# A change to a kernel

A Trainium2 kernel in Tile. Each change is traced through the code before it is run; then its result is given, and at the end why.

## The inputs

From the reference program:

~~~python
D_MODEL = 1024
BATCH = 1
SEQ = 1024
DEPTH = 1
N_Q_HEADS = 8
N_KV_HEADS = 2
HEAD_DIM = 64
WINDOW = 128
ATTN_BLOCK = WINDOW
ROPE_THETA = 10000.0
MLSTM_HEADS = 4
MLSTM_HEAD_DIM = 128
MLSTM_CHUNK = 64
CONV_WIDTH = 4
D_FF = -(-8 * D_MODEL // (3 * 256)) * 256
NORM_EPS = 1e-6
ATTN_Q_WIDTH = N_Q_HEADS * HEAD_DIM
ATTN_KV_WIDTH = N_KV_HEADS * HEAD_DIM
MLSTM_WIDTH = MLSTM_HEADS * MLSTM_HEAD_DIM
IN_SPLIT_SIZES = (ATTN_Q_WIDTH, ATTN_KV_WIDTH, ATTN_KV_WIDTH,
                  MLSTM_WIDTH, MLSTM_WIDTH, MLSTM_WIDTH, MLSTM_WIDTH,
                  MLSTM_HEADS, MLSTM_HEADS, D_MODEL, D_MODEL)
IN_WIDTH = sum(IN_SPLIT_SIZES)
RET_HEADS = 8
DSA_HEADS = 8
RET_WIDTH = RET_HEADS * HEAD_DIM
DSA_WIDTH = DSA_HEADS * HEAD_DIM
MIX_WIDTH = RET_WIDTH + DSA_WIDTH
IDX_HEADS = 8
IDX_DIM = 64
TOPK_MAX = 256
RET_CHUNK = 128
Q_BLOCK = 128
D_FF_2 = 2816
CONV_WIDTH_2 = 3
EPS = 1e-6
_drawn_inputs = setup_inputs
def setup_inputs(seed=0):
    out = dict(first_inputs(seed))
    for name, value in second_inputs(seed + 1).items():
        if name != "x":
            out[name + "_2"] = value
    return out
def setup_inputs(seed=0):
    import zlib
    import numpy as np
    out = dict(_drawn_inputs(seed))
    spreads = {}
    factors = {'conv_b': 8.0,
     'attn_sinks': 7.722,
     'mix_norm_post_2': 4.027,
     'ffn_norm_pre_2': 3.753,
     'ffn_norm_post_2': 5.511,
     'conv_b_2': 7.57}
    for name, (base, spread) in spreads.items():
        noise = np.random.default_rng([zlib.crc32(name.encode()), seed]).standard_normal(out[name].shape)
        drawn = base * np.exp(spread * noise) if base else spread * noise
        out[name] = __import__('jax').numpy.asarray(drawn.astype(out[name].dtype))
    for name, factor in factors.items():
        out[name] = (out[name] * factor).astype(out[name].dtype)
    return out
~~~

## The kernel

This version passes the check below. Parts that the changes do not touch are left out, as marked.

~~~python
import itertools
import math
from contextlib import ExitStack
import numpy as np
import concourse.bass as bass
from concourse import mybir
F32 = mybir.dt.float32
F32R = mybir.dt.float32r
BF16 = mybir.dt.bfloat16
I32 = mybir.dt.int32
AF = mybir.ActivationFunctionType
ALU = mybir.AluOpType
AX = mybir.AxisListType
P = 128
S = 1024
D = 1024
NT = S // P
KT = D // P
NF = 22
EPS = 1e-6
HALF = 512
R_BADA, R_GPREM, R_GPOSTM, R_GPREF, R_GPOSTF = 0, 6, 7, 8, 9
R_MPRE2, R_MPOST2, R_FPRE2, R_FPOST2 = 10, 11, 12, 13
C_CONV2W, C_CONV2B = 0, 3 * 2 * NF
C_CONVW = C_CONV2B + 2 * NF
# ... lines 26 to 29 left out
NCOLS = C_BADA + 16
# ... lines 31 to 48 left out
class Steps:
    def __init__(self):
        self.now, self.due, self.quota = 0, {}, 0.0
    def at(self, lag, fn, early=False):
        self.due.setdefault((self.now + lag, early), []).append(fn)
    def run(self, early=False):
        for fn in self.due.pop((self.now, early), []):
            fn()
class Builder:
    def __init__(self, tc, I, out, dbg=None):
        self.tc, self.nc, self.I, self.out, self.dbg = tc, tc.nc, I, out, dbg or {}
    def pool(self, es, name, bufs=1, space=None):
        kw = dict(name=name, bufs=bufs, reuse_waits="tile")
        if space is not None:
            kw["space"] = space
        return es.enter_context(self.tc.tile_pool(**kw))
    def setup(self, es):
        nc = self.nc
        self.big = self.pool(es, "big", 3)
        self.wp = self.pool(es, "wp")
        self.cp = self.pool(es, "cp")
        self.rows = self.pool(es, "rows", 3)
        self.psp = es.enter_context(self.tc.tile_pool(name="psp", bufs=8, space=bass.MemoryType.PSUM))
        self.dram = es.enter_context(self.tc.tile_pool(name="dram", bufs=1, space=bass.MemoryType.DRAM))
        self.ident = self.cp.tile([P, P], F32, name="ident")
        nc.sync.dma_start(self.ident, self.I["ident"])
        self.cols = self.cp.tile([P, NCOLS], F32, name="cols")
# ... lines 76 to 84 left out
    def ps(self):
        return self.psp.tile([P, 512], F32, tag="pa", bufs=3, name="pa")
    def pd(self):
        return self.psp.tile([P, 512], F32, tag="pd", bufs=4, name="pd")
    def bigtile(self, shape, dt):
        return self.big.tile(shape, dt, tag="big", name="big")
    def mm3(self, ps, lh, ll, rh, rl, start, stop):
        mm = self.nc.tensor.matmul
        mm(ps, lh, rh, start=start, stop=False)
        mm(ps, lh, rl, start=False, stop=False)
        mm(ps, ll, rh, start=False, stop=stop)
    def row(self, src):
        t = self.rows.tile([P, D], F32, tag="row", name="row")
        self.nc.sync.dma_start(t, src.partition_broadcast(P))
        return t
    def rstd(self, pool, ssum, n, width, eps=EPS):
        nc = self.nc
        v = pool.tile([P, width], F32, tag="rs_v", bufs=8, name="rs_v")
        nc.vector.tensor_scalar(v, ssum, 1.0 / n, eps, op0=ALU.mult, op1=ALU.add)
        r = pool.tile([P, width], F32, tag="rs_r", bufs=8, name="rs_r")
        nc.gpsimd.tensor_tensor(out=r, in0=v, in1=self.mhalf[:, :width], op=ALU.pow)
        return r
    def transpose_split(self, x, tbl, big, kt0, nkt):
        nc = self.nc
        for g in range(0, nkt, 4):
            ps = self.ps()
            for k in range(4):
                nc.tensor.transpose(ps[:, k * P : (k + 1) * P], x[:, (g + k) * P : (g + k + 1) * P], self.ident)
            src = ps.rearrange("p (k t) -> p k t", k=4)
# ... lines 114 to 126 stand in the diff
            steps.at(math.ceil(lag), fn, early=lag != int(lag))
        def run(slots):
            for slot in slots:
                steps.run(early=True)
# ... lines 131 to 146 stand in the diff
                nc.vector.scalar_tensor_tensor(x, y, r, x, op0=ALU.mult, op1=ALU.add)
# ... lines 148 to 159 stand in the diff
            if tb % 4 == 0:
# ... lines 161 to 167 stand in the diff
            square(ps[:, :256], sss[:, tb, u : u + 1])
        def proj(u, tb):
            def slot():
                part(u, tb, self.tok_major(bigs, tb, *W["o", u], 256))
                if u == 3:
# ... lines 173 to 249 stand in the diff
                self.mm3(ps, hidden[f][:, 0, tok], hidden[f][:, 1, tok], w[0][:, cw], w[1][:, cw], n == 0, n == len(fs) - 1)
            a = acc[0][:, tb, c * 512 : (c + 1) * 512]
            if gs[0] == 0:
                nc.vector.tensor_copy(a, ps)
            else:
                nc.vector.tensor_add(a, a, ps)
# ... lines 256 to 286 stand in the diff
                nc.sync.dma_start(xs[:, tb, :], x_mid[tb * P : (tb + 1) * P, :])
            halves = [slice(c * 512, (c + 1) * 512) for c in range(2)]
            ready = []
            def store(tb, y, r, parts):
                x = xs[:, tb, :]
# ... lines 292 to 322 stand in the diff
            if c:
                end(tb)
        def second(tb):
            both(g[1:], tb)
            end(tb)
        n = 4
        slots = [lambda tb=tb: both(g[:1], tb) for tb in range(n, NT)]
        slots += [lambda tb=tb, c=c: merged(tb, c) for tb in range(n) for c in range(2)]
        lead = [lambda tb=tb: fn(tb, self.tok_major(nxt, tb, *W[unit], 256)) for tb in range(NT)]
        k = len(slots)
        slots += [lambda tb=tb: second(tb) for tb in range(n, NT)]
        for i in range(3):
            slots.insert(k + 2 + 2 * i, lead[i])
        slots += lead[3:]
        at = {0: lambda: fetch("dn", G - 1, (1, 2, 2, 3)),
              5: lambda: fetch(*unit, (k - 5, k - 5, k - 4, k - 4), lo_engine=lambda i: nc.vector if i % 2 else nc.gpsimd),
# ... lines 339 to 344 stand in the diff
        tile = lambda: self.rows.tile([P, D], F32, tag="row", name="row")
        g = (R_GPOSTM, None, R_GPREF, R_GPOSTF)[j]
        c0 = D * (2 + j)
        acc = tile()
        nc.gpsimd.memset(acc, 0.0)
        nc.sync.dma_start(acc[0:1, :], self.I["b_ada"][:, c0 : c0 + D])
        raws = []
        for k in range(KT + 1):
            if k < KT:
                raws.append(tile())
                nc.sync.dma_start(raws[k], self.I["w_ada"][k * P : (k + 1) * P, c0 : c0 + D])
            if k:
                nc.vector.scalar_tensor_tensor(acc, raws[k - 1], self.ccol[:, k - 1 : k], acc, op0=ALU.mult, op1=ALU.add)
                yield
        if g is not None:
            gv = tile()
            nc.sync.dma_start(gv[0:1, :], self.I["rowvecs"][g : g + 1, :])
        for c in range(2):
            cs = slice(c * 512, (c + 1) * 512)
            ps = self.pd()
            nc.tensor.matmul(ps, self.ones, acc[:, cs], start=True, stop=True)
            if g is None:
                nc.vector.tensor_copy(acc[0:1, cs], ps[0:1, :])
            else:
                nc.vector.scalar_tensor_tensor(acc[0:1, cs], ps[0:1, :], 1.0 if j == 2 else 0.0, gv[0:1, cs], op0=ALU.add, op1=ALU.mult)
            yield
        nc.sync.dma_start(self.modrow[j : j + 1, :], acc[0:1, :])
    def first_unit(self, steps, pool, gp):
        nc, I = self.nc, self.I
        xs = self.bigtile([P, NT, D], F32)
        xt = self.bigtile([P, KT, S], F32)
        ss = pool.tile([P, NT], F32, name="n1_ss")
# ... lines 377 to 380 left out
        for tb in range(NT):
# ... lines 382 to 401 left out
        for _ in range(4):
            load()
        def stat(tb):
            junk = pool.tile([P, D], BF16, tag="junk", bufs=1, name="junk")
# ... lines 406 to 409 left out
        def scale(tb):
            nc.vector.tensor_scalar(xs[:, tb, :], xs[:, tb, :], ss[:, tb : tb + 1], None, op0=ALU.mult)
        def turn(tb):
            for g in range(2):
# ... lines 414 to 417 left out
                dst, src = xt[:, g * 4 : g * 4 + 4, tb * P : (tb + 1) * P], ps.rearrange("p (k t) -> p k t", k=4)
# ... lines 419 to 426 left out
        for _ in range(4):
            steps.run(early=True)
            steps.now += 1
        bigs = [self.bigtile([P, 2, KT, HALF], F32R) for _ in range(2)]
        sums = self.ps().rearrange("p (s i j n) -> p s i j n", s=4, i=2, j=2)
        pss = [self.pd() if tb < 4 else self.psp.tile([P, 512], F32, tag="py", bufs=1, name="py") if tb == 4 else self.ps() for tb in range(NT - 1)]
# ... lines 433 to 460 left out
        def product(tb, k, ps):
            h, c, tok = tb // 4, slice(k * 264, (k + 1) * 264), slice(tb % 4 * P, (tb % 4 + 1) * P)
            self.mm3(ps[:, :264], bigs[h][:, 0, k, tok], bigs[h][:, 1, k, tok], w[0][:, c], w[1][:, c], k == 0, k == KT - 1)
# ... lines 464 to 481 left out
        def last():
            ps = self.ps()
            for k in range(KT):
                product(NT - 1, k, ps)
            return ps
        return bigs, pss, last, w2
    def tok_major(self, bigs, tb, wh, wl, n):
        big, tok = bigs[tb // 4], slice(tb % 4 * P, (tb % 4 + 1) * P)
        ps = self.pd()
# ... lines 491 to 494 left out
    def weights_later(self, steps, src, lags, n=2048, lo_engine=None, dst=None, hi_engine=None):
        nc = self.nc
        raw = self.wp.tile([P, n], F32, tag="raw", bufs=1, name="raw")
# ... lines 498 to 511 left out
        for i, lag in enumerate(lags):
# ... lines 513 to 515 left out
        return self.mx.tile([P, 256], F32, tag="t1k", bufs=self.rings[0], name=name)
    def t2k(self, name, dt=F32):
        return self.mx.tile([P, 512], dt, tag="t2k", bufs=self.rings[1], name=name)
# ... lines 519 to 541 left out
        for h, dst in enumerate(dsts):
# ... lines 543 to 546 left out
        st = self.t2k("qs", F32R)
# ... lines 548 to 552 left out
    def stack_heads(self, st, dst, dve=False):
        nc = self.nc
        ps = self.ps()
# ... lines 556 to 577 left out
        for scale in (4096.0, 1.0):
# ... lines 579 to 585 left out
        cs = self.rows.tile([P, 2, NT, 64], F32, tag="row", name="cs1")
# ... lines 587 to 625 left out
            def turn():
                it["qt"] = self.t2k("qt", F32R)
                self.stack_heads(it["q"], it["qt"])
# ... lines 629 to 651 left out
            def scale():
                den = it["den"]
                nc.vector.reciprocal(den, den)
                for a in range(2):
                    s = it["s"][a][:, : 2 * n].rearrange("p (j t) -> p j t", j=2)
                    nc.gpsimd.tensor_tensor(out=s, in0=s, in1=den[:, 2 * a : 2 * a + 2, None].to_broadcast([P, 2, n]), op=ALU.mult)
# ... lines 658 to 676 left out
            def finish():
                yt = self.t1k("yt")
                nc.scalar.activation(yt, it["y"][:, :256], AF.Copy)
                nc.sync.dma_start(self.ya[:, 2 * g : 2 * g + 2, tb * P : (tb + 1) * P], yt.rearrange("p (j t) -> p j t", j=2))
# ... lines 681 to 691 left out
        rows = self.bigtile([P, 8, S], F32)
        ig, f, e, b, m, t5 = (rows[0:H, i, :] for i in range(6))
        for kind, dst in enumerate((ig, f)):
# ... lines 695 to 702 left out
        nc.scalar.activation(e, e, AF.Exp, scale=-1.0)
# ... lines 704 to 709 left out
        nc.scalar.activation(e, e, AF.Ln, bias=1.0)
# ... lines 711 to 758 left out
        ps = self.ps()
# ... lines 760 to 772 left out
            raw = self.mx.tile([P, 3 + HALF], F32, tag="craw", bufs=2, name="craw")
# ... lines 774 to 786 left out
        st = {"qk": qk, "tho": tho}
# ... lines 788 to 900 left out
        self.nc.scalar.activation(tg, ps, AF.Tanh, scale=0.5)
# ... lines 902 to 904 left out
        raw = self.rows.tile([P, S], F32, tag="row", name="yraw")
# ... lines 906 to 911 left out
        def fetch(j, h):
            f, tok = 2 * u + j, slice(h * HALF, (h + 1) * HALF)
            ts[j, h] = []
            for b in range(2):
                tg = self.mx.tile([P, HALF], F32, tag=f"mtg{b}", bufs=3 - b, name="mtg")
                nc.sync.dma_start(tg, (self.tga, self.tgm)[b][:, f, tok])
                ts[j, h].append(tg)
# ... lines 919 to 945 left out
        steps = Steps()
        seq = [("qa", 0), ("qa", 1)]
# ... lines 948 to 951 left out
        def tick(body, pace=1.0):
# ... lines 953 to 990 left out
                                def body():
                                    ps = self.pd()
                                    tok = slice(h * HALF, (h + 1) * HALF)
                                    for k in range(4):
                                        c = slice(b * 1024 + k * 256 + j * P, b * 1024 + k * 256 + (j + 1) * P)
                                        self.mm3(ps, w[0][:, c], w[1][:, c], ys[b][:, 0, k, tok], ys[b][:, 1, k, tok], k == 0, k == 3)
                                    part(j, h, b, ps)
# ... lines 998 to 1032 left out
                                def body():
                                    for k in range(4 * half, 4 * half + 4):
                                        c = slice(k * 256 + j * P, k * 256 + (j + 1) * P)
                                        self.mm3(ps, w[0][:, c], w[1][:, c], bigs[h][:, 0, k, :], bigs[h][:, 1, k, :], k == 0, k == KT - 1)
                                    if half:
                                        fn(j, h, ps)
# ... lines 1039 to 1053 left out
        nc, I = self.nc, self.I
# ... lines 1055 to 1075 left out
        nc, I = self.nc, self.I
# ... lines 1077 to 1105 left out
                rl = self.rows.tile([P, S], F32, tag="row", name="rl")
# ... lines 1107 to 1135 left out
        for i, tb in enumerate(tbs):
# ... lines 1137 to 1160 left out
        order = [i for i in reversed(range(n))]
# ... lines 1162 to 1174 left out
        lo, hi, up = (tile(k, I32) for k in ("lo", "hi", "up"))
        lo, hi, ua = lo[:, a0:], hi[:, a0:], up[:, a0:]
        nc.vector.tensor_scalar(lo, ta, 0xFFFF, None, op0=ALU.bitwise_and)
        nc.vector.tensor_scalar(lo, lo, 1.0, None, op0=ALU.add)
        nc.vector.tensor_scalar(hi, ta, 16, 0xFFFF, op0=ALU.logical_shift_right, op1=ALU.bitwise_and)
        nc.vector.tensor_scalar(ua, lo, 16, None, op0=ALU.logical_shift_right)
        nc.vector.tensor_tensor(out=hi, in0=hi, in1=ua, op=ALU.add)
        nc.vector.tensor_scalar(lo, lo, 0xFFFF, None, op0=ALU.bitwise_and)
        nc.vector.scalar_tensor_tensor(ua, hi, 16, lo, op0=ALU.logical_shift_left, op1=ALU.bitwise_or)
# ... lines 1184 to 1196 left out
        for i, tb in reversed(list(enumerate(tbs))):
# ... lines 1198 to 1200 left out
            eq = self.rows.tile([P, S], F32, tag="row", name="tk_eq")
            cum = self.rows.tile([P, S], F32, tag="row", name="tk_cum")
# ... lines 1203 to 1224 left out
        def turn(v, dst, tb):
            ps = self.ps()
            for j in range(2):
                nc.tensor.transpose(ps[:, j * P : (j + 1) * P], v[:, j * P : (j + 1) * P], self.ident)
            nc.scalar.activation(dst[:, :, tb * P : (tb + 1) * P], ps[:, :256].rearrange("p (j t) -> p j t", j=2), AF.Copy)
# ... lines 1230 to 1295 left out
        def finish(tb, o):
            ps = self.ps()
            for j in range(2):
                nc.tensor.transpose(ps[:, j * P : (j + 1) * P], o[:, j * P : (j + 1) * P], self.ident)
            yt = self.t1k("ryt")
            nc.scalar.activation(yt, ps[:, :256], AF.Copy)
            nc.sync.dma_start(self.ret[:, 2 * g : 2 * g + 2, tb * P : (tb + 1) * P], yt.rearrange("p (j t) -> p j t", j=2))
# ... lines 1303 to 1308 left out
    def sparse_load(self, steps, k, qts, lags, dve=False):
# ... lines 1310 to 1312 left out
            def fetch():
                q.append(self.rows.tile([P, 512], F32, tag="row", name="daq"))
                self.nc.sync.dma_start(q[0], self.aq[tb * P : (tb + 1) * P, :])
# ... lines 1316 to 1321 left out
        for i, tb in enumerate((NT - 1 - k, k)):
# ... lines 1323 to 1352 left out
        def scale(s, den):
            nc.vector.reciprocal(den, den)
            o = 0
            for i, tb in enumerate(tbs):
                n = (tb + 1) * P
                nc.gpsimd.tensor_tensor(out=s[:, o : o + n], in0=s[:, o : o + n], in1=den[:, i : i + 1].to_broadcast([P, n]), op=ALU.mult)
                o += n
# ... lines 1360 to 1374 left out
                    pos[tb] = self.psp.tile([P, 512], F32, tag="py", bufs=1, name="py") if tb == tbs[0] else self.pd()
# ... lines 1376 to 1385 left out
        def finish(tb):
            src = pos[tb].rearrange("p (k t) -> p k t", k=4)
            tok = slice(tb % 4 * P, (tb % 4 + 1) * P)
            hi = out[tb // 4][:, 0, 4:8, tok]
            nc.scalar.activation(hi, src, AF.Copy)
            nc.vector.tensor_sub(out[tb // 4][:, 1, 4:8, tok], src, hi.bitcast(F32))
        return head
    def block2_mixer(self, bigs, w):
# ... lines 1394 to 1396 left out
        with ExitStack() as es:
# ... lines 1398 to 1421 left out
            units = [("kx", 0), ("iq", 0), ("iq", 1), ("aq", 1)] + [(n, g) for g in range(2) for n in ("rq", "rk", "rv", "rg")]
            ret = None
            quota = 0
            for i, (name, g) in enumerate(units):
                tbs = range(2 if name == "iq" else 0, NT)
                m = len(tbs)
                if name == "kx":
                    fn = self.index_unit(steps, kit)
                elif name == "iq":
                    fn = self.index_scores(steps, g, kit, qring, isc)
                elif name == "aq":
                    fn = self.sparse_queries(g)
                else:
                    if name == "rq":
                        ret = self.retention_units(steps, g)
                    fn = ret[name]
                nxt = units[i + 1] if i + 1 < len(units) else ("wout2", 0)
# ... lines 1439 to 1461 left out
            def ret_part(i, eng):
                h, kt = divmod(i, 4)
                raw = self.rows.tile([P, HALF], F32, tag="row", name="rraw")
                nc.sync.dma_start(raw, self.ret[:, kt, h * HALF : (h + 1) * HALF])
                hi = out[h][:, 0, kt, :]
                nc.scalar.activation(hi, raw, AF.Copy)
                eng.tensor_tensor(out=out[h][:, 1, kt, :], in0=raw, in1=hi.bitcast(F32), op=ALU.subtract)
            for k in range(NT // 2):
                head = self.sparse_pair(steps, k, qts, sring, pring, isc, out)
                for h in range(8):
                    if h == 0 and k < NT // 2 - 1:
                        nxt = load(k + 1, ((0, 1, 3, 5, 7), (3, 4, 6, 8, 10)))
# ... lines 1474 to 1477 left out
                    steps.run()
                    if k and h in (0, 7):
                        ret_part(2 * k - 2 + h // 7, nc.gpsimd)
                    steps.now += 1
                qts = nxt
            for i in (6, 7):
                ret_part(i, nc.vector)
            held = {}
            while steps.due:
                steps.run(early=True)
                if len(held) < 3:
                    held[len(held)] = self.tok_major(out, len(held), *w, 256)
                steps.run()
                steps.now += 1
        return out, held, (w, w2)
    def run(self):
        I = self.I
        vec = lambda i: self.row(I["rowvecs"][i : i + 1, :])
        mod = lambda i: self.row(self.modrow[i : i + 1, :])
        with ExitStack() as es:
            self.setup(es)
            x1 = self.dram.tile([S, D], F32, name="x1_d")
            x2 = self.dram.tile([S, D], F32, name="x2_d")
            x3 = self.dram.tile([S, D], F32, name="x3_d")
            self.aq = self.dram.tile([S, 512], F32, name="aq_d")
# ... lines 1503 to 1523 stand in the diff
    w = w[:, cols]
    return np.ascontiguousarray(w.reshape(-1, P, w.shape[1]).transpose(1, 0, 2)).reshape(P, -1)
# ... lines 1526 to 1532 stand in the diff
    t, n = {}, 0
    for name, count in (("qa", 2), ("pair0", 4), ("pair1", 4), ("ga", 4), ("gm", 4), ("br", 4), ("wout", 4), ("gu", NF),
                        ("dn", NF // 2), ("kx", 1), ("iq", 2), ("aq", 2), ("rq", 2), ("rk", 2), ("rv", 2), ("rg", 2),
                        ("wout2", 4), ("gu2", NF), ("dn2", NF // 2)):
        t[name] = n
        n += count
    return t
UNITS = _unit_table()
def host_arrays(inp):
    a = {k: np.asarray(v) for k, v in inp.items()}
    f = np.float32
    groups = []
    def add(name, units):
        assert UNITS[name] == sum(len(g) for g in groups)
        groups.append(units)
    w = a["w_in"][0]
    add("qa", _pairs(w[:, 0:512], 2))
    for p in range(2):
        add(f"pair{p}", [_unit(w, slice(768 + j * 512 + p * 256, 768 + j * 512 + (p + 1) * 256)) for j in range(4)])
    add("ga", _pairs(w[:, 2824:3848], 4))
    add("gm", _pairs(w[:, 3848:4872], 4))
    wa, wm = a["w_branch_attn"][0], a["w_branch_mlstm"][0]
    add("br", [np.concatenate([x, y], 1) for x, y in zip(_pairs(wa, 4), _pairs(wm, 4))])
    add("wout", _pairs(a["w_out"][0], 4))
    add("gu", _gate_up(a["w_ffn_gate"][0], a["w_ffn_up"][0]))
    add("dn", _down(a["w_ffn_down"][0]))
# ... lines 1559 to 1623 left out
~~~

## The check

Each version is built for the chip and then run in the instruction-level simulator with its race detector on. The run must end, and the outputs must be finite and agree with the reference within bounds. A version can fail by a data race, a semaphore race, a deadlock, NaN or inf, wrong values, a read of memory that it has not written, or a refusal by the build. The simulator fills memory that was never written with NaN and refuses most reads of bytes that still belong to an earlier tile. Tile gives a tile its slot at its first write; tiles of one tag take their slots in the order in which the code first writes them, while other ready work may be reordered; a deadlock over slots is found when the kernel is built.

## Change 1, to the kernel above

~~~diff
--- before.py
+++ after.py
@@ -114,13 +114,19 @@
             hi, lo = (big[:, i, kt0 + g : kt0 + g + 4, tbl * P : (tbl + 1) * P] for i in range(2))
             nc.scalar.activation(hi, src, AF.Copy)
             nc.vector.tensor_sub(lo, src, hi.bitcast(F32))
-    def dense(self, pool, bigs, held, w0, names, x_src, x_mid, x_dst, rows, rows2, conv, ahead=None):
+    def dense(self, name, bigs, held, w0, names, x_src, x_mid, x_dst, rows, rows2, conv, ahead=None):
         nc = self.nc
         steps = Steps()
         W = {("o", i): w for i, w in enumerate(w0)}
         src = lambda kind, i: self.I["wu"][UNITS[names.get(kind, kind)] + i]
         grow, arow, shift = rows
-        mid, nxt = [], []
+        nxt = []
+        esx, eso = ExitStack(), ExitStack()
+        px = self.pool(esx, name + "x")
+        ring = 4 if conv else 6
+        raws = [px.tile([P, 2 + S], F32, name=f"craw{j}") for j in range(2)] if conv else None
+        h_d = self.dram.tile([NF, P, S], F32, name=name + "_h")
+        t_d = self.dram.tile([3, P, D], F32, name=name + "_t")
         def fetch(kind, i, lags, **kw):
             W[kind, i] = self.weights_later(steps, src(kind, i), lags, **kw)
         def after(lag, fn):
@@ -131,16 +137,22 @@
                 slot()
                 steps.run()
                 steps.now += 1
+        pools = {"c": px, "o": self.pool(eso, name + "o")}
         def load(tb, x):
-            xin = pool.tile([P, D], F32, tag="xin", bufs=2 if conv else 3, name="xin")
+            xin = pools["o"].tile([P, D], F32, tag="xin", bufs=2 if conv or pools["c"] is px else 3, name="xin")
             nc.sync.dma_start(xin, x[tb * P : (tb + 1) * P, :])
             return xin
+        def temp(nm="wt"):
+            return px.tile([P, HALF], F32, tag="wt", bufs=ring, name=nm)
         def square(x, ss):
-            junk = pool.tile([P, D], BF16, tag="junk", bufs=1, name="junk")
+            if pools["c"] is px:
+                junk = px.tile([P, D], BF16, tag="wt", bufs=ring, name="junk")
+            else:
+                junk = pools["c"].tile([P, D], BF16, tag="junk", bufs=1, name="junk")
             nc.scalar.activation(junk[:, : x.shape[1]], x, AF.Square, accum_out=ss)
         def column(tag, width=1):
-            return pool.tile([P, width], F32, tag=tag, bufs=8, name=tag)
-        def residual(tb, y, r, xin, dst, row, shift, lags):
+            return pools["c"].tile([P, width], F32, tag=tag, bufs=8, name=tag)
+        def residual(tb, y, r, xin, dst, row, shift, lags, out=None, ready=None):
             ss = column("ss")
             def add():
                 x = xin()
@@ -148,12 +160,15 @@
                 nc.sync.dma_start(dst[tb * P : (tb + 1) * P, :], x)
                 if row is not None:
                     square(x, ss)
-                    after(lags[1], lambda: scale(x, self.rstd(pool, ss, D, 1)))
+                    after(lags[1], lambda: scale(x, self.rstd(pools["c"], ss, D, 1)))
             def scale(x, r2):
                 def apply():
-                    nc.vector.scalar_tensor_tensor(y, x, r2, row, op0=ALU.mult, op1=ALU.mult)
+                    o = x if out else y
+                    nc.vector.scalar_tensor_tensor(o, x, r2, row, op0=ALU.mult, op1=ALU.mult)
                     if shift is not None:
-                        nc.gpsimd.tensor_tensor(out=y, in0=y, in1=shift, op=ALU.add)
+                        (nc.vector if out else nc.gpsimd).tensor_tensor(out=o, in0=o, in1=shift, op=ALU.add)
+                    if out:
+                        out[tb] = o
                 after(lags[2], apply)
             after(lags[0], add)
         def turn(x, tb, dst):
@@ -161,7 +176,8 @@
                 dst.append(self.bigtile([P, 2, KT, HALF], F32R))
             self.transpose_split(x[:, tb, :], tb % 4, dst[-1], 0, KT)
         mix = self.bigtile([P, NT, D], F32)
-        sss = pool.tile([P, NT, 4], F32, name="mss")
+        sss = px.tile([P, NT, 4], F32, name="mss")
+        yrow = {tb: mix[:, tb, :] for tb in range(NT - 2)}
         def part(u, tb, ps):
             c = slice(u * 256, (u + 1) * 256)
             nc.vector.tensor_mul(mix[:, tb, c], ps[:, :256], grow[:, c])
@@ -173,77 +189,259 @@
                     xin = load(tb, x_src)
                     ss = column("ss")
                     nc.vector.reduce_sum(ss, sss[:, tb, :], axis=AX.X)
-                    residual(tb, mix[:, tb, :], self.rstd(pool, ss, D, 1), lambda: xin, x_mid, arow, shift, (1, 1, 0.5))
-                    if tb == 3:
-                        for i in range(4):
-                            after(2 * i + 0.5, lambda t=i: turn(mix, t, mid))
-                    if tb == 7:
-                        for i in range(4):
-                            after(2 * i + 0.5, lambda t=4 + i: turn(mix, t, mid))
+                    residual(tb, mix[:, tb, :], self.rstd(pools["c"], ss, D, 1), lambda: xin, x_mid, arow, shift, (1, 1, 0.5),
+                             out=yrow if tb >= NT - 2 else None)
             return slot
-        def hid_tile(shape):
-            return pool.tile(shape, F32R, tag="hid", bufs=4, name="hid")
+        X, xt = {}, {}
+        def combo(m):
+            if m not in X:
+                if m == 3:
+                    X[m] = px.tile([P, 2, 4, HALF], F32R, name="xq")
+                else:
+                    pair = {1: (1, 2), 2: (1, 2), 5: (5, 6), 6: (5, 6), 7: (7, 4), 4: (7, 4)}[m]
+                    t = self.bigtile([P, 2, 2, 4, HALF], F32R)
+                    for i, j in enumerate(pair):
+                        X[j] = t[:, i]
+            return X[m]
+        def block(m, p):
+            e, o = 2 * p, 2 * p + 1
+            tb, half = {1: (e, 0), 2: (e, 1), 3: (o, 1), 5: (e, 0), 6: (o, 1), 7: (o, 0), 4: (e, 1)}[m]
+            return yrow[tb][:, half * HALF : (half + 1) * HALF]
+        def turn_block(m, p):
+            dst = combo(m)
+            s = xt[p][:, (m == 4) * HALF : (m == 4) * HALF + HALF] if m in (7, 4) and p in xt else block(m, p)
+            ps = self.ps()
+            for k in range(4):
+                nc.tensor.transpose(ps[:, k * P : (k + 1) * P], s[:, k * P : (k + 1) * P], self.ident)
+            v = ps.rearrange("p (k t) -> p k t", k=4)
+            hi, lo = (dst[:, i, :, p * P : (p + 1) * P] for i in range(2))
+            nc.scalar.activation(hi, v, AF.Copy)
+            nc.vector.tensor_sub(lo, v, hi.bitcast(F32))
+        def combine(p, eng):
+            e, o = yrow[2 * p], yrow[2 * p + 1]
+            e1, e2, o1, o2 = e[:, :HALF], e[:, HALF:], o[:, :HALF], o[:, HALF:]
+            for out, a, b in ((e1, o1, e1), (o1, o2, o1), (o2, o2, e1), (e2, e2, o2)):
+                eng.tensor_tensor(out=out, in0=a, in1=b, op=ALU.subtract)
+            if p < 3:
+                nc.sync.dma_start(t_d[p, :, :HALF], o1)
+                nc.sync.dma_start(t_d[p, :, HALF:], e2)
+        def back(p):
+            xt[p] = self.rows.tile([P, D], F32, tag="row", name="xt")
+            nc.sync.dma_start(xt[p], t_d[p])
+        tags = itertools.cycle(["wx", "whi", "wlo", "whi", "wlo"])
+        quarters = {"n": 0}
+        raw, sums, wq = {}, {}, {}
+        def raw_load(f):
+            raw[f] = self.wp.tile([P, 2048], F32, tag="raw", bufs=1, name="raw")
+            nc.sync.dma_start(raw[f], src("gu", f))
+        def prep(f, m, eng):
+            n = quarters["n"]
+            quarters["n"] += 1
+            if n % 2 == 0:
+                tag = next(tags)
+                pl, bufs = (px, 1) if tag == "wx" else (self.wp, 2)
+                quarters["t"] = pl.tile([P, 2, 2, HALF], F32R, tag=tag, bufs=bufs, name=tag)
+            w = wq[f, m] = quarters["t"][:, n % 2]
+            a11, a12, a21, a22 = (raw[f][:, i * HALF : (i + 1) * HALF] for i in range(4))
+            sub = lambda a, b, op=ALU.subtract: total(a, b, op)
+            def total(a, b, op):
+                t = px.tile([P, HALF], F32, tag="ws", bufs=3, name="ws")
+                nc.vector.tensor_tensor(out=t, in0=a, in1=b, op=op)
+                return t
+            if m in (6, 5, 3) and (f, 5) not in sums:
+                sums[f, 5] = sub(a21, a22, ALU.add)
+                sums[f, 6] = sub(sums[f, 5], a11)
+            if m == 3:
+                sums[f, 3] = sub(a12, sums[f, 6])
+            if m == 7:
+                sums[f, 7] = sub(a11, a21)
+            s = {1: a11, 2: a12, 4: a22}.get(m)
+            if s is None:
+                s = sums[f, m]
+            nc.scalar.activation(w[:, 0], s, AF.Copy)
+            eng.tensor_tensor(out=w[:, 1], in0=s, in1=w[:, 0].bitcast(F32), op=ALU.subtract)
+        banks, tt = {}, {}
+        even = lambda x: x.rearrange("p (b e t) -> p b e t", e=2, t=P)[:, :, 0]
+        odd = lambda x: x.rearrange("p (b e t) -> p b e t", e=2, t=P)[:, :, 1]
+        four = lambda x: x.rearrange("p (b t) -> p b t", t=P)
+        def multiply(f, m, c, special):
+            b = {1: "A", 2: "A", 6: "B", 7: "B", 4: "B", 5: "Z", 3: "Y" if special else "Z"}[m]
+            first = (f, b) not in banks or special and m in (1, 3)
+            if (f, b) not in banks:
+                banks[f, b] = self.ps() if b == "B" else self.pd()
+            ps, w, x = banks[f, b], wq[f, m], X[m]
+            for k in range(4):
+                lh, ll = w[:, 0, k * P : (k + 1) * P], w[:, 1, k * P : (k + 1) * P]
+                for i, (l, r) in enumerate(((lh, x[:, 0, k, c]), (lh, x[:, 1, k, c]), (ll, x[:, 0, k, c]))):
+                    nc.tensor.matmul(ps[:, c], l, r, start=first and k == 0 and i == 0, stop=k == 3 and i == 2, skip_group_check=True)
+        def plus(out, a, b):
+            nc.vector.tensor_tensor(out=out, in0=a, in1=b, op=ALU.add)
+        def after_product(f, m, special, c):
+            A, B, Z = (banks.get((f, k)) for k in "ABZ")
+            t = tt.setdefault(f, {})
+            if m == 1:
+                if "t1" not in t:
+                    t["t1"] = temp()
+                nc.scalar.activation(t["t1"][:, c], A[:, c], AF.Copy)
+            elif m == 6:
+                t["u2"] = temp()
+                plus(t["u2"], t["t1"], B)
+                if special:
+                    plus(t["u2"], t["u2"], banks[f, "Y"])
+                    c12(f)
+            elif m == 7:
+                t["w"] = temp()
+                plus(t["w"], t["t1"], B)
+                if conv:
+                    plus(odd(raws[1][:, 2:]), four(t["w"]), four(Z))
+                else:
+                    plus(t["w"], t["w"], Z)
+                    if special:
+                        product(f, 1)
+            elif m == 2:
+                if special and c.start == 0:
+                    return
+                if conv:
+                    nc.scalar.activation(even(raws[0][:, 2:]), four(A), AF.Copy)
+                else:
+                    t["sg"] = temp()
+                    nc.scalar.activation(t["sg"], A, AF.Silu)
+            elif m == 3 and not special:
+                c12(f)
+                if not conv:
+                    product(f, 1)
+            elif m == 4:
+                if conv:
+                    plus(even(raws[1][:, 2:]), four(t["t1"]), four(B))
+                else:
+                    plus(t["t1"], t["t1"], B)
+                    product(f, 0)
+        def c12(f):
+            t, Z = tt[f], banks[f, "Z"]
+            if conv:
+                plus(odd(raws[0][:, 2:]), four(t["u2"]), four(Z))
+            else:
+                plus(t["u2"], t["u2"], Z)
+                nc.scalar.activation(t["u2"], t["u2"], AF.Silu)
+        def product(f, o):
+            t = tt[f]
+            h, u = (t["u2"], t["w"]) if o else (t["sg"], t["t1"])
+            (nc.gpsimd if o else nc.vector).tensor_tensor(out=h, in0=h, in1=u, op=ALU.mult)
+            nc.sync.dma_start(h_d[f, :, o * HALF : (o + 1) * HALF], h)
+        def conv_start(f, j):
+            col = j * NF + f
+            cv = tt[f]["cv", j] = pools["v"].tile([P, S], F32, tag=f"cv{j}", bufs=1, name="cv")
+            nc.scalar.activation(cv, raws[j][:, 2:], AF.Identity, scale=self.cols[:, C_CONV2W + 4 * NF + col : C_CONV2W + 4 * NF + col + 1],
+                                 bias=self.cols[:, C_CONV2B + col : C_CONV2B + col + 1])
+        def conv_taps(f, j):
+            col = j * NF + f
+            cv = tt[f]["cv", j]
+            for i in (1, 0):
+                wc = self.cols[:, C_CONV2W + i * 2 * NF + col : C_CONV2W + i * 2 * NF + col + 1]
+                nc.vector.scalar_tensor_tensor(cv, raws[j][:, i : i + S], wc, cv, op0=ALU.mult, op1=ALU.add)
+            if j == 0:
+                nc.scalar.activation(cv, cv, AF.Silu)
+        def conv_end(f):
+            g, u = tt[f]["cv", 0], tt[f]["cv", 1]
+            nc.vector.tensor_tensor(out=g, in0=g, in1=u, op=ALU.mult)
+            nc.sync.dma_start(h_d[f], g)
         for tb, ps in held.items():
             part(0, tb, ps)
         first = [tb for tb in (5, 6, 7, 0, 1, 2, 3, 4) if tb not in held] if held else list(range(NT))
         slots = [(0, tb) for tb in first] + [(1, tb) for tb in range(NT)]
         slots += [(2, 0), (2, 1), (3, 0), (3, 1)] + [(u, tb) for tb in range(2, NT) for u in (2, 3)]
-        calls = {(1, 0): lambda: fetch("o", 2, (1, 2, 3, 4)), (1, 5): lambda: fetch("o", 3, (3, 3, 4, 4)),
-                 (3, 1): lambda: fetch("gu", 0, (4, 5, 6, 7), dst=hid_tile), (2, 6): lambda: fetch("gu", 1, (4, 5, 6, 7))}
+        calls = {(1, 0): [lambda: fetch("o", 2, (1, 2, 3, 4))], (1, 5): [lambda: fetch("o", 3, (3, 3, 4, 4))]}
         if ("o", 1) not in W:
-            calls[0, 0] = lambda: fetch("o", 1, range(4, 8))
-        run([(lambda s=s: (calls.get(s, int)(), proj(*s)())) for s in slots])
-        hidden, acc = {}, []
-        rows2 = rows2()
-        raws = [pool.tile([P, 2 + HALF], F32, name=f"craw{j}") for j in range(2)] if conv else None
-        def gate_up(f):
-            w = W["gu", f]
-            pss, cs, ends = {}, {}, {}
-            def convolve(h, j, ps):
-                col = j * NF + f
-                wc = [self.cols[:, C_CONV2W + i * 2 * NF + col : C_CONV2W + i * 2 * NF + col + 1] for i in range(3)]
-                bc = self.cols[:, C_CONV2B + col : C_CONV2B + col + 1]
-                raw = raws[j]
-                if h == 0:
-                    nc.gpsimd.memset(raw[:, 0:2], 0.0)
-                else:
-                    nc.gpsimd.tensor_copy(raw[:, 0:2], ends[j])
-                nc.scalar.activation(raw[:, 2:], ps, AF.Copy)
-                if h == 0:
-                    ends[j] = pool.tile([P, 2], F32, tag=f"end{j}", bufs=2, name="cend")
-                    nc.gpsimd.tensor_copy(ends[j], raw[:, HALF : HALF + 2])
-                cv = cs[j] = pool.tile([P, HALF], F32, tag=f"cv{j}", bufs=1, name="cv")
-                nc.scalar.activation(cv, ps, AF.Identity, scale=wc[2], bias=bc)
-                nc.vector.scalar_tensor_tensor(cv, raw[:, 1 : 1 + HALF], wc[1], cv, op0=ALU.mult, op1=ALU.add)
-                nc.vector.scalar_tensor_tensor(cv, raw[:, 0:HALF], wc[0], cv, op0=ALU.mult, op1=ALU.add)
-            def product(h):
-                if f not in hidden:
-                    hidden[f] = hid_tile([P, 2, S])
-                hi, lo = (hidden[f][:, i, h * HALF : (h + 1) * HALF] for i in range(2))
-                g, u = (cs[0], cs[1]) if conv else (pss[0], pss[1])
-                sg = pool.tile([P, HALF], F32, tag="sg", bufs=1 if conv else 2, name="sg")
-                nc.scalar.activation(sg, g, AF.Silu)
-                nc.vector.tensor_mul(sg, sg, u)
-                nc.scalar.activation(hi, sg, AF.Copy)
-                nc.gpsimd.tensor_tensor(out=lo, in0=sg, in1=hi.bitcast(F32), op=ALU.subtract)
-            def slot(h, j, half):
-                if half == 0:
-                    pss[j] = self.pd()
-                for k in range(4 * half, 4 * half + 4):
-                    c = slice(k * 256 + j * P, k * 256 + (j + 1) * P)
-                    self.mm3(pss[j], w[0][:, c], w[1][:, c], mid[h][:, 0, k, :], mid[h][:, 1, k, :], k == 0, k == KT - 1)
-                if half:
-                    if conv:
-                        convolve(h, j, pss[j])
-                    if j:
-                        product(h)
-            return [lambda h=h, j=j, half=half: slot(h, j, half) for h in range(2) for j in range(2) for half in range(2)]
+            calls[0, 0] = [lambda: fetch("o", 1, range(4, 8))]
+        d = lambda m, p: lambda: turn_block(m, p)
+        q = lambda f, m, eng=nc.gpsimd: lambda: prep(f, m, eng)
+        if conv:
+            calls[2, 2] = [lambda: [nc.gpsimd.memset(r[:, 0:2], 0.0) for r in raws]]
+        calls[2, 4] = [lambda: raw_load(0), d(3, 0), d(1, 0)]
+        calls[3, 4] = [d(2, 0)]
+        calls[2, 5] = [lambda: combine(0, nc.gpsimd)]
+        calls[3, 5] = [d(3, 1), d(1, 1)]
+        calls[2, 6] = [d(2, 1), q(0, 1)]
+        calls[3, 6] = [lambda: combine(1, nc.gpsimd), q(0, 3)]
+        calls[3, 7] = [d(3, 2), d(1, 2)]
+        run([(lambda s=s: ([fn() for fn in calls.get(s, ())], proj(*s)())) for s in slots])
+        lo, hi = slice(0, 256), slice(256, HALF)
+        post = []
+        def slot(f, m, pre=(), c=slice(0, HALF), special=False):
+            def body():
+                for fn in post:
+                    fn()
+                post.clear()
+                for fn in pre:
+                    fn()
+                multiply(f, m, c, special)
+                post.append(lambda: after_product(f, m, special, c))
+            return body
+        v = nc.vector
+        run([
+            slot(0, 1, [d(2, 2), lambda: combine(2, nc.gpsimd), q(0, 2)], lo, True),
+            slot(0, 3, [d(5, 0), d(6, 0), q(0, 5)], lo, True),
+            slot(0, 2, [d(5, 1), d(6, 1), q(0, 6)], lo, True),
+            slot(0, 1, [d(5, 2), d(6, 2), d(1, 3), d(3, 3), d(2, 3), lambda: [back(p) for p in range(3)], lambda: combine(3, v), q(0, 7)], hi, True),
+            slot(0, 3, [d(7, 0), d(4, 0), q(0, 4)], hi, True),
+            slot(0, 2, [d(7, 1), d(4, 1)], hi, True),
+            slot(0, 5, [d(5, 3), d(6, 3), lambda: raw_load(1)], special=True),
+            slot(0, 6, [d(7, 2), d(4, 2), q(1, 1)], special=True),
+            slot(0, 7, [d(7, 3), d(4, 3), q(1, 6)], special=True),
+            slot(0, 4, [q(1, 5), q(1, 7)], special=True),
+        ])
+        eso.close()
+        if conv:
+            pools["v"] = self.pool(eso, name + "v")
+        order = (1, 6, 5, 7, 2, 3, 4)
+        groups, hidden = {}, {}
+        def hid_piece(f, c, hraw, eng):
+            hi, lo = (hidden[f][:, i, c * HALF : (c + 1) * HALF] for i in range(2))
+            s = hraw[:, c * HALF : (c + 1) * HALF]
+            nc.scalar.activation(hi, s, AF.Copy)
+            eng.tensor_tensor(out=lo, in0=s, in1=hi.bitcast(F32), op=ALU.subtract)
+        def first_hidden():
+            t = self.bigtile([P, 4, 2, S], F32R)
+            for i in range(4):
+                hidden[i] = t[:, i]
+        def early_hid(f):
+            hr = self.rows.tile([P, S], F32, tag="row", name="hraw")
+            nc.sync.dma_start(hr, h_d[f])
+            groups[f] = hr
+        for f in range(1, NF):
+            pre = [[] for _ in range(7)]
+            if conv:
+                g = f - 1
+                pre[0] += [lambda g=g: conv_start(g, 0)]
+                pre[1] += [lambda g=g: conv_taps(g, 0), lambda g=g: conv_start(g, 1)]
+                pre[2] += [lambda g=g: conv_taps(g, 1)]
+                pre[3] += [lambda g=g: conv_end(g)]
+            if f == 1:
+                pre[0] += [q(1, 2), q(1, 3)]
+                pre[1] += [q(1, 4)]
+            else:
+                pre[0] += [q(f, 3, v if conv else nc.gpsimd), q(f, 4)]
+            if f + 1 < NF:
+                pre[1] += [lambda f=f: raw_load(f + 1)]
+                for i in range(5):
+                    pre[2 + i] += [q(f + 1, order[i], v if conv and i in (2, 4) else nc.gpsimd)]
+            else:
+                pre[1] += [lambda: [early_hid(i) for i in range(3)]]
+                pre[2] += [lambda: fetch("dn", 0, (1, 2, 3, 4), lo_engine=lambda i: v if i % 2 else nc.gpsimd)]
+                pre[3] += [first_hidden, lambda: hid_piece(0, 0, groups[0], v)]
+                pre[4] += [lambda: hid_piece(0, 1, groups[0], nc.gpsimd), lambda: hid_piece(1, 0, groups[1], v)]
+                pre[5] += [lambda: hid_piece(1, 1, groups[1], nc.gpsimd)]
+                pre[6] += [lambda: early_hid(3)]
+            run([slot(f, m, pre[i]) for i, m in enumerate(order)])
+        f = NF - 1
+        acc = []
+        tokens = (lambda tb: slice(tb * P, (tb + 1) * P)) if conv else (lambda tb: slice(tb % 2 * HALF + tb // 2 * P, tb % 2 * HALF + tb // 2 * P + P))
         def down(gs, tb, c):
             if not acc:
                 acc.append(self.bigtile([P, NT, D], F32))
             ps = self.pd()
             fs = [2 * g + i for g in gs for i in range(2)]
-            tok = slice(tb * P, (tb + 1) * P)
+            tok = tokens(tb)
             for n, f in enumerate(fs):
                 w = W["dn", f // 2]
                 cw = slice(f % 2 * D + c * 512, f % 2 * D + (c + 1) * 512)
@@ -256,31 +454,56 @@
         def both(gs, tb):
             for c in range(2):
                 down(gs, tb, c)
+        def tail(i):
+            for fn in post:
+                fn()
+            post.clear()
+            if conv:
+                if i == 0:
+                    conv_start(f, 0)
+                    conv_taps(f, 0)
+                    conv_start(f, 1)
+                elif i == 1:
+                    conv_taps(f, 1)
+                    conv_end(f)
+                    eso.close()
+            if i == 1:
+                esx.close()
+                self.end_pool = pools["c"] = pools["o"] = self.pool(eso, name + "d")
+        def hid_load(f):
+            if f % 2 == 0:
+                t = pools["o"].tile([P, 2, 2, S], F32R, tag="hid", bufs=2, name="hid")
+                hidden[f], hidden[f + 1] = t[:, 0], t[:, 1]
+            groups[f] = pools["o"].tile([P, S], F32, tag="hraw", bufs=2 if conv else 1, name="hraw")
+            nc.sync.dma_start(groups[f], h_d[f])
+        def hid_later(g, lags):
+            for i in range(2):
+                f = 2 * g + i
+                steps.at(lags[3 * i], lambda f=f: hid_load(f), early=True)
+                for c in range(2):
+                    steps.at(lags[3 * i + 1 + c], lambda f=f, c=c: hid_piece(f, c, groups[f], v if c else nc.gpsimd), early=True)
+        G = NF // 2
+        g = (G - 2, G - 1)
+        rows2v = []
+        for n in range(G - 2):
+            fetch("dn", n + 1, range(4, 8))
+            if n == 0:
+                for i in range(4):
+                    steps.at(1 + i, lambda i=i: hid_piece(2 + i // 2, i % 2, groups[2 + i // 2], v if i % 2 else nc.gpsimd), early=True)
+                steps.at(7, lambda: rows2v.extend(rows2()), early=True)
+            else:
+                hid_later(n + 1, (0, 1, 2, 2, 4, 5))
+            run([(lambda n=n, tb=tb: (tail(tb) if n == 0 and tb < 2 else None, both((n,), tb))) for tb in range(NT)])
+        hid_later(g[1], (0, 1, 1, 1, 2, 3))
         def finish(tb, xin, row):
             a = acc[0][:, tb, :]
             ss = column("ss")
             square(a, ss)
             def scale():
-                r = self.rstd(pool, ss, D, 1)
-                nc.gpsimd.tensor_tensor(out=a, in0=a, in1=rows2[0], op=ALU.mult)
+                r = self.rstd(pools["c"], ss, D, 1)
+                nc.gpsimd.tensor_tensor(out=a, in0=a, in1=rows2v[0], op=ALU.mult)
                 residual(tb, a, r, xin, x_dst, row, None, (1, 1, 1))
             after(1, scale)
-        a, b = gate_up(0), gate_up(1)
-        run(a[:4] + b[:4] + a[4:])
-        fetch("gu", 2, range(4))
-        run(b[4:])
-        seq, ready = [], 2
-        G = NF // 2
-        for n in range(G - 2):
-            f = min(NF, 2 * n + 3)
-            seq += [("gu", i) for i in range(ready, f)] + [("dn", n)]
-            ready = f
-        seq += [("gu", f) for f in range(ready, NF)]
-        g = (G - 2, G - 1)
-        for i, (kind, n) in enumerate(seq):
-            slots = gate_up(n) if kind == "gu" else [lambda tb=tb: both((n,), tb) for tb in range(NT)]
-            fetch(*(seq + [("dn", g[0])])[i + 1], range(4, 8))
-            run(slots)
         if ahead is None:
             xs = self.bigtile([P, NT, D], F32)
             for tb in range(NT):
@@ -292,31 +515,32 @@
                 for h in parts:
                     nc.vector.scalar_tensor_tensor(x[:, h], y[:, h], r, x[:, h], op0=ALU.mult, op1=ALU.add)
                     nc.sync.dma_start(x_dst[tb * P : (tb + 1) * P, h], x[:, h])
-            def slot(tb, c):
+            def last(tb, c):
                 h = halves[c]
                 if c == 0:
-                    ready.append((column("ss2", 2), pool.tile([P, D], F32, tag="xin", bufs=2, name="yout")))
+                    ready.append((column("ss2", 2), pools["o"].tile([P, D], F32, tag="xin", bufs=2, name="yout")))
                 ss, y = ready[tb]
                 down(g[1:] if tb < 4 else g, tb, c)
                 a = acc[0][:, tb, h]
                 square(a, ss[:, c : c + 1])
-                (nc.vector if c else nc.gpsimd).tensor_tensor(out=y[:, h], in0=a, in1=rows2[0][:, h], op=ALU.mult)
+                (nc.vector if c else nc.gpsimd).tensor_tensor(out=y[:, h], in0=a, in1=rows2v[0][:, h], op=ALU.mult)
                 if c:
                     st = column("ss")
                     nc.vector.tensor_add(st, ss[:, 0:1], ss[:, 1:2])
-                    r = self.rstd(pool, st, D, 1)
+                    r = self.rstd(pools["c"], st, D, 1)
                     if tb < NT - 1:
                         after(1, lambda: store(tb, y, r, [slice(0, D)]))
                     else:
                         store(tb, y, r, halves)
             fetch("dn", g[1], (2, 2, 3, 3))
-            run([lambda tb=tb: both(g[:1], tb) for tb in range(4)] + [lambda tb=tb, c=c: slot(tb, c) for tb in range(NT) for c in range(2)])
+            run([lambda tb=tb: both(g[:1], tb) for tb in range(4)] + [lambda tb=tb, c=c: last(tb, c) for tb in range(NT) for c in range(2)])
+            eso.close()
             return None, None
         (unit, then), fn = ahead
         def end(tb):
             xin = []
             steps.at(1, lambda: xin.append(load(tb, x_mid)), early=True)
-            finish(tb, lambda: xin[0], rows2[1])
+            finish(tb, lambda: xin[0], rows2v[1])
             after(5.5, lambda: turn(acc[0], tb, nxt))
         def merged(tb, c):
             down(g, tb, c)
@@ -339,6 +563,7 @@
               k + 4: lambda: fetch(*then, range(4, 8))}
         run([(lambda i=i, s=s: (at.get(i, int)(), s())) for i, s in enumerate(slots)])
         assert not steps.due
+        eso.close()
         return nxt, W[then]
     def ada_rest(self, j):
         nc = self.nc
@@ -1503,21 +1728,19 @@
             ET = mybir.EngineType
             es.enter_context(self.tc.manual_schedule(engines={ET.PE, ET.DVE, ET.Activation, ET.Pool}))
             bigs, w0 = self.block1_mixer()
-            with ExitStack() as es2:
-                pool = self.pool(es2, "of1")
+            if True:
                 def queries(tb, ps):
                     if tb == 0:
-                        self.mx, self.rings = pool, (5, 0)
+                        self.mx, self.rings = self.end_pool, (5, 0)
                         cs = self.rows.tile([P, 2, NT, 64], F32, tag="row", name="cs2")
                         self.nc.sync.dma_start(cs, I["cossin2"])
                         self.cos, self.sin = cs[:, 0], cs[:, 1]
                     self.sparse_queries(0)(tb, ps)
-                bigs, w0 = self.dense(pool, bigs, {}, w0, {"o": "wout", "gu": "gu", "dn": "dn"}, I["x"], x1, x2, (mod(0), mod(2), mod(1)),
+                bigs, w0 = self.dense("of1", bigs, {}, w0, {"o": "wout", "gu": "gu", "dn": "dn"}, I["x"], x1, x2, (mod(0), mod(2), mod(1)),
                                       lambda: (mod(3), vec(R_MPRE2)), False, ((("aq", 0), ("kx", 0)), queries))
             bigs, held, w0 = self.block2_mixer(bigs, w0)
-            with ExitStack() as es2:
-                pool = self.pool(es2, "of2")
-                self.dense(pool, bigs, held, w0, {"o": "wout2", "gu": "gu2", "dn": "dn2"}, x2, x3, self.out,
+            if True:
+                self.dense("of2", bigs, held, w0, {"o": "wout2", "gu": "gu2", "dn": "dn2"}, x2, x3, self.out,
                            (vec(R_MPOST2), vec(R_FPRE2), None), lambda: (vec(R_FPOST2), None), True)
 INV_FREQ = (np.float64(10000.0) ** (-np.arange(32) / 32.0)).astype(np.float32)
 def _unit(w, cols):
@@ -1526,7 +1749,11 @@
 def _pairs(w, n, width=256):
     return [_unit(w, slice(i * width, (i + 1) * width)) for i in range(n)]
 def _gate_up(g, u):
-    return [_unit(np.concatenate([g[:, i * P : (i + 1) * P], u[:, i * P : (i + 1) * P]], 1), slice(None)) for i in range(NF)]
+    units = []
+    for i in range(NF):
+        c = slice(i * P, (i + 1) * P)
+        units.append(np.concatenate([_unit(x[h * HALF : (h + 1) * HALF], c) for x in (g, u) for h in range(2)], 1))
+    return units
 def _down(w):
     return [_unit(w[i * 256 : (i + 1) * 256], slice(None)) for i in range(NF // 2)]
 def _unit_table():
~~~

### Trace

1. The hunks in order.
 - `dense` signature: pools `px`, `o`; DRAM tiles `h_d` [22,128,1024] and `t_d` [3,128,1024]; `craw` becomes [P, 2+1024].
 - `load`, `temp`, `square`, `column`, `residual`: pools move; tags `xin`, `wt`, `junk`; `out=` keeps tb 6 and 7 in their `xin` tiles.
 - Projection and gate/up: seven-product scheme, big tiles X, weights `wx`/`whi`/`wlo`, sums `ws`, PSUM A/Y/Z (tag pd) and B (tag pa), hidden spilled to `h_d`.
 - Down: `tail`, pool `d`, `hid` reloaded from `h_d`, token permutation.
 - End phases, `run`, `_gate_up`: renamed pools, weight layout in half-K blocks.

2. Algebra. The raw quarters are a11, a12 = gate halves and a21, a22 = up halves. `combine` writes e1 = B12−B11 (T1), o1 = B22−B12 (T3), o2 = B22−T1 (T2), e2 = B21−T2 (−T4). Sums are S1 = a21+a22, S2 = S1−a11, S4 = a12−S2, S3 = a11−a21. Then A = P1+P2 = C11; t1+B after 6 is U2; adding 7 gives U3; with Z = P5, w is C22; Z = P5+P3 gives C12; B with product 4 added gives C21 since the sign sits in e2. All four blocks are right. `_unit(x[h*512:...], c)` yields [P, 4·128], matching the `k * P` slices and four K blocks in X.

3. When is yrow ready? Dense 1 has 32 projection slots; u=3 falls on 18, 19, 21, 23, 25, 27, 29, 31. `add` runs at T+1, `scale` at T+2, `apply` at T+3 early. The applies are at 21, 22, 24, 26, 28, 30, 32, 34. `d(3,0)` and `d(1,0)` at 24 need rows 1 and 0; `d(3,1)` at 27 needs row 3 (26); `d(3,2)` at 31 needs row 5 (30); `d(3,3)` at special index 3 = 35 needs row 7 (34). Each follows its writer. `combine` for p=0 (26), 1 (29), 2 (32), 3 (35) follows the turns 1, 2, 3 of the same p. The in-place overwrite is safe.

4. Do big slots run out? At 24 the first X pair needs a slot; `bigs[0]` has its last read at (3,3) = 23. X56 is first written at special index 1, after (3,7). X74 is first written by `d(7,0)` at index 4, with `mix` as the remaining slot. Its last readers are `d(5,2)`, `d(6,2)` at index 3; p=0..2 of 7 and 4 come from `xt`, p=3 from `xin` tiles. That closes without a cycle.

5. `xt` takes three `row` slots at index 3. `grow` ends at 31, `arow` and `shift` end in the apply at 34. All three end before `back`, so no slot wait points forward. `t_d` was written by `combine(0..2)` before `back` reads it. The two `xin` slots hold tb 6 and tb 7; tb 5's tile ended with its apply at 30, before tb 7 is loaded at 31.

6. Written bits. Special bank A: product 1 on columns 0–255 with start, product 2 on them without, then product 1 on 256–511 with start, then product 2 on them. The Trainium skill says in its PSUM page that a first matmul clears the bits of the whole bank, not the data. Does the second start spoil columns 0–255? Their accumulation ended at index 2, and hi columns have their bits set again by product 1. Bank Y has one product per half. B starts only at 6, and Z only at 5. `after_product` for 1 copies A lo at index 1, before product 2 adds at index 2; for 6 it reads B before 7 adds. Regular order 1,6,5,7,2,3,4 reads Z for C22 before product 3 enters it. Every read sees the intended partial sum.

7. PSUM slots. A, Y, Z of f=0 and A of f=1 make four pd tiles; Z of f=1 replaces A0, whose last read is earlier. In pa, B0 is read last at the start of f=1 slot 0, before B1 is written at slot 1. No cycle.

8. Weight tiles. Quarters n share five tiles of two, so n even replaces n−10 and n−9. For f≥2, n is prepared at global slot n−5 or n−6, after slot n−9 has multiplied at the latest by n−7. For f=0/1: tile wx (0,1),(0,3) ends at index 4 and is rewritten at index 9; whi (0,2),(0,5) ends at index 6 and is rewritten in f=1. The first `whi` write is at index 0, after ("o",2) ended at 30. `ws` with three: order S1, S2, S3, S4; S4 replaces S1, read last by prep 5; the next S1 comes after the last reads of S3, by prep 7, and of S2, for S4. f=0 goes S1, S2, S4, S3, with S3 at index 3 after prep 5 at index 1. `raw(f+1)` loads in pre[1], after the last prep of f; f=1 puts `q(1,4)` ahead of it.

9. Convolution. Columns 0:2 of `raws` are set to zero at (2,2); the rest is filled by even/odd writes. f's last write (after 4) is in `post`, run ahead of `conv_start(g,0)` at slot 0. `raws[1]` is overwritten at slot 4 and `raws[0]` at slot 5, after taps at slots 1 and 2. The tap index `C_CONV2W + 4*NF + col` is the old i=2. The `wt` ring of 4 covers t1, u2, w and the next t1; of1's ring of 6 covers its four.

10. Hidden. At f=21, `first_hidden` needs 4·2·1024·4 = 32768 bytes in a big slot; X56 ended at slot 2, and it is written at slot 3. Were X12's slot given instead, product 2 waits neither for the hidden pieces nor for anything queued behind them, so no cycle forms. `early_hid(3)` follows both pieces of f=0. `dn 0` at slot 2 finds free `whi`/`wlo` (tiles 73 and 72 are consumed). In the down loop, group n+1 loads in n with two `hid` slots; group 10 replaces 8 and is complete at step 3, before both groups are used at step 4. `hraw` with one slot: f=4's second piece is queued ahead of `hid_load(5)` at lag 2. `h_d[21]` is written in `tail`, long before it loads. Non-conv `tokens` gives tb%2·512 + tb//2·128, matching the even/odd spill.

11. Space by old against new pool. Old of1: hid 32768, xin 12288, junk 2048, sg 4096, t1k 5120, small tags. About 57 KB. New of1: `px`+`o` about 52 KB; pool `d` is 32768+4096+12288+2048+5120+768 = 57088 against 57216. New of2: px 48064 + 8192 for `o` or `v` = 56256. None exceeds what fit before.

12. Legality. Each `plus` has one PSUM input; Pool ops (`combine`, prep subtract, `product`) touch SBUF only; F32R tiles are written as F32R. Pools close in reverse order: `o`/`v` ahead of `px`. `skip_group_check=True` is an argument whose handling is not printed.

13. Weighing. No fault was met. The riskiest new access is X74 taking `mix`'s slot; `s = xt[p][...] if m in (7, 4) and p in xt` together with `back` at index 3 closes it. Residual risks are the unprinted `weights_later` tags and rounding growth of the seven-product form ahead of block 2's top-k, both modest given the three-pass split. The forecast is a pass.

Verdict before the run: it passes the check (chance of passing: 80 in 100).

### Result

The version passed the check. It also gave the right result on a Trainium2 chip.

## Why change 1 passed

A near version deadlocked:

~~~text
DeadlockException: Deadlock detected!
Tile raw_12966 (needed by I-12967, InstDMACopy from kernel.py::726) is waiting for a slot of tag 'raw' (without tag= or offset=, a tile's tag is its name) of pool 'wp' (bufs=1); all of that tag's slots are held by raw_12575.
Tile xin_12481 (needed by I-12482, InstDMACopy from kernel.py::143) is waiting for a slot of tag 'xin' (without tag= or offset=, a tile's tag is its name) of pool 'of1d' (bufs=2); all of that tag's slots are held by xin_12400, xin_12449.
If the tiles on a line above must be live at the same time, raise bufs= for their tag or give some of them another tag.
  line 1850, in kernel: with tile.TileContext(nc) as tc:
~~~

From that version to this one (the hunks that bear on the fault; 6 others are left out):

~~~diff
--- before.py
+++ after.py
@@ -140,5 +140,5 @@
         pools = {"c": px, "o": self.pool(eso, name + "o")}
         def load(tb, x):
-            xin = pools["o"].tile([P, D], F32, tag="xin", bufs=2, name="xin")
+            xin = pools["o"].tile([P, D], F32, tag="xin", bufs=2 if conv or pools["c"] is px else 3, name="xin")
             nc.sync.dma_start(xin, x[tb * P : (tb + 1) * P, :])
             return xin
@@ -474,16 +471,16 @@
                 esx.close()
                 self.end_pool = pools["c"] = pools["o"] = self.pool(eso, name + "d")
-        def hid_load(g):
-            t = pools["o"].tile([P, 2, 2, S], F32R, tag="hid", bufs=2, name="hid")
+        def hid_load(f):
+            if f % 2 == 0:
+                t = pools["o"].tile([P, 2, 2, S], F32R, tag="hid", bufs=2, name="hid")
+                hidden[f], hidden[f + 1] = t[:, 0], t[:, 1]
+            groups[f] = pools["o"].tile([P, S], F32, tag="hraw", bufs=2 if conv else 1, name="hraw")
+            nc.sync.dma_start(groups[f], h_d[f])
+        def hid_later(g, lags):
             for i in range(2):
-                hidden[2 * g + i] = t[:, i]
-                hr = pools["o"].tile([P, S], F32, tag="hraw", bufs=2, name="hraw")
-                nc.sync.dma_start(hr, h_d[2 * g + i])
-                groups[2 * g + i] = hr
-        def hid_later(g, lags):
-            steps.at(lags[0], lambda: hid_load(g), early=True)
-            for i, lag in enumerate(lags[1:]):
-                f = 2 * g + i // 2
-                steps.at(lag, lambda f=f, i=i: hid_piece(f, i % 2, groups[f], v if i % 2 else nc.gpsimd), early=True)
+                f = 2 * g + i
+                steps.at(lags[3 * i], lambda f=f: hid_load(f), early=True)
+                for c in range(2):
+                    steps.at(lags[3 * i + 1 + c], lambda f=f, c=c: hid_piece(f, c, groups[f], v if c else nc.gpsimd), early=True)
         G = NF // 2
         g = (G - 2, G - 1)
@@ -496,7 +493,7 @@
                 steps.at(7, lambda: rows2v.extend(rows2()), early=True)
             else:
-                hid_later(n + 1, (0, 1, 2, 3, 4))
+                hid_later(n + 1, (0, 1, 2, 2, 4, 5))
             run([(lambda n=n, tb=tb: (tail(tb) if n == 0 and tb < 2 else None, both((n,), tb))) for tb in range(NT)])
-        hid_later(g[1], (0, 1, 1, 2, 3))
+        hid_later(g[1], (0, 1, 1, 1, 2, 3))
         def finish(tb, xin, row):
             a = acc[0][:, tb, :]
~~~

Pass. The tightest place is the `xin` ring of pool `of1d` in the end phase of the first `dense`. There `end(tb)` loads `xin` early at T+1. `finish` calls `scale` at T+1, `add` reads the tile at T+2, and `apply` reads it last at T+4.

The ends fall in slots 5, 7, 9, 11, 12, 13, 15, 17, so tb 3, 4 and 5 end in slots 11, 12 and 13. The `add` of tb 5 and the `apply` of tb 3 both fall in step 15. The `add` is registered first, because `finish`'s `scale` is queued during slot 13's body and tb 3's rstd `scale` only by that step's `add`.

With two buffers, tb 5's load waits for tb 3's slot, whose last reader stands behind tb 5's `add` in the manually scheduled vector stream: a cycle. The message names `xin` of `of1d` with `bufs=2` and two holders; that they are tb 3 and tb 4 is likely. The `raw` wait is likely a consequence.

`bufs=2 if conv or pools["c"] is px else 3` gives tb 5 a free slot. The third buffer's 4096 bytes match those saved by `bufs=2 if conv else 1` on `hraw`, and `hid_later` now puts each load after the previous row's pieces. The slot rule is Tile's, in the message; the order comes from the code.

The trace in hindsight. The outcome was right, but the trace did not test the place that broke the near version: step 5 follows `xin` only through the projection and first products, and step 11 counts three buffers (12288 bytes) without asking why. None of the steps fails. Recounted: applies at 21 to 34, the five-tile weight ring and the 57088 bytes hold.

Step 10 did decide the related `hraw` ring, quoting "f=4's second piece is queued ahead of `hid_load(5)`". Step 13 ranks X74's slot highest, while the evidence points to `xin`. The left-out tags of `weights_later` and the unprinted `skip_group_check` stayed open in steps 12 and 13; the build and the runs settle them for this version, as they do the rounding doubt.

To carry over. When a change moves a ring to another pool or alters its `bufs`, lay out load, first read and last read for the tightest run of iterations, and check that within a shared step the new tile's first reader is not issued ahead of the old tile's last reader.
